# A change to a kernel

A Trainium2 kernel in raw Bass. Each change is traced through the code before it is run; then its result is given, and at the end why.

## The inputs

From the reference program:

~~~python
D_MODEL = 1024
BATCH = 1
SEQ = 512
DEPTH = 2
CHUNK = 64
HEAD_DIM = 64
NORM_EPS = 1e-6
D_FF = 2816
A_HEADS = 4
A_LEFT_CHUNKS = 8
A_REL_PAST = 128
A_REL_SIZE = CHUNK + A_REL_PAST
B_HEADS = 4
B_CONV = 4
C_Q_HEADS = 8
C_KV_HEADS = 2
C_WINDOW = 128
C_WINDOW_CHUNKS = C_WINDOW // CHUNK
ROPE_THETA = 10000.0
N_BRANCH = 3
N_ADA = 9
A_W = A_HEADS * HEAD_DIM
B_W = B_HEADS * HEAD_DIM
C_QW = C_Q_HEADS * HEAD_DIM
C_KVW = C_KV_HEADS * HEAD_DIM
IN_SIZES = (A_W, A_W, A_W, 3 * B_W, B_W, B_HEADS, B_HEADS, C_QW, C_KVW, C_KVW, N_BRANCH * D_MODEL)
IN_TOTAL = 3 * A_W + 4 * B_W + 2 * B_HEADS + C_QW + 2 * C_KVW + N_BRANCH * D_MODEL
F32 = jnp.float32
kernel_name = 'hybrid_chunk_causal_encoder_block'
_drawn_inputs = setup_inputs
def setup_inputs(seed: int = 0) -> dict:
    key = jax.random.key(seed)
    ks = jax.random.split(key, 24)
    def nrm(k, shape, scale):
        return jax.random.normal(k, shape, jnp.float32) * scale
    def gain(k, shape):
        return 1.0 + 0.05 * jax.random.normal(k, shape, jnp.float32)
    dt = jnp.exp(jax.random.uniform(ks[12], (DEPTH, B_HEADS), jnp.float32, math.log(1e-3), math.log(1e-1)))
    return {
        'x': nrm(ks[0], (BATCH, SEQ, D_MODEL), 1.0),
        'c': nrm(ks[1], (BATCH, D_MODEL), 1.0),
        'ada_w': nrm(ks[2], (DEPTH, D_MODEL, N_ADA * D_MODEL), 0.5 * D_MODEL ** -0.5),
        'ada_b': nrm(ks[3], (DEPTH, N_ADA * D_MODEL), 0.1),
        'ffn1_norm_g': gain(ks[4], (DEPTH, D_MODEL)),
        'ffn1_w_in': nrm(ks[5], (DEPTH, D_MODEL, 2 * D_FF), D_MODEL ** -0.5),
        'ffn1_w_out': nrm(ks[6], (DEPTH, D_FF, D_MODEL), D_FF ** -0.5),
        'mix_norm_g': gain(ks[7], (DEPTH, D_MODEL)),
        'mix_w_in': nrm(ks[8], (DEPTH, D_MODEL, IN_TOTAL), D_MODEL ** -0.5),
        'a_rel_bias': nrm(ks[9], (DEPTH, A_HEADS, A_REL_SIZE), 0.5),
        'b_conv_w': nrm(ks[10], (DEPTH, B_CONV, 3 * B_W), B_CONV ** -0.5),
        'b_a_log': jnp.log(jax.random.uniform(ks[11], (DEPTH, B_HEADS), jnp.float32, 1.0, 16.0)),
        'b_dt_bias': dt + jnp.log(-jnp.expm1(-dt)),
        'b_norm_g': gain(ks[13], (DEPTH, HEAD_DIM)),
        'c_sinks': nrm(ks[14], (DEPTH, C_Q_HEADS), 1.0),
        'w_up_a': nrm(ks[15], (DEPTH, A_W, D_MODEL), A_W ** -0.5),
        'w_up_b': nrm(ks[16], (DEPTH, B_W, D_MODEL), B_W ** -0.5),
        'w_up_c': nrm(ks[17], (DEPTH, C_QW, D_MODEL), C_QW ** -0.5),
        'mix_w_out': nrm(ks[18], (DEPTH, D_MODEL, D_MODEL), D_MODEL ** -0.5),
        'ffn2_norm_g': gain(ks[19], (DEPTH, D_MODEL)),
        'ffn2_w_in': nrm(ks[20], (DEPTH, D_MODEL, 2 * D_FF), D_MODEL ** -0.5),
        'ffn2_w_out': nrm(ks[21], (DEPTH, D_FF, D_MODEL), D_FF ** -0.5),
        'final_norm_g': gain(ks[22], (D_MODEL,)),
    }
def setup_inputs(seed=0):
    import zlib
    import numpy as np
    out = dict(_drawn_inputs(seed))
    spreads = {}
    factors = {'ffn1_norm_g': 5.019,
     'mix_norm_g': 3.318,
     'a_rel_bias': 3.478,
     'b_norm_g': 6.765,
     'c_sinks': 46.651,
     'ffn2_norm_g': 5.062}
    for name, (base, spread) in spreads.items():
        noise = np.random.default_rng([zlib.crc32(name.encode()), seed]).standard_normal(out[name].shape)
        drawn = base * np.exp(spread * noise) if base else spread * noise
        out[name] = jnp.asarray(drawn.astype(out[name].dtype))
    for name, factor in factors.items():
        out[name] = (out[name] * factor).astype(out[name].dtype)
    return out
~~~

## The kernel

This version passes the check below. Parts that the changes do not touch are left out, as marked.

~~~python
from contextlib import ExitStack
import numpy as np
import concourse.bass as bass
from concourse import mybir
F32 = mybir.dt.float32
F32R = mybir.dt.float32r
ALU = mybir.AluOpType
ACT = mybir.ActivationFunctionType
AX = mybir.AxisListType
P = 128
D_MODEL, SEQ, DEPTH = 1024, 512, 2
CHUNK, HEAD = 64, 64
# ... lines 13 to 15 left out
TT = SEQ // P
# ... lines 17 to 23 left out
SUB = 60
MIX = SUB
M_C, M_A, M_IN = 8, 31, 44
U_UP, U_OUT = MIX + M_IN, MIX + M_IN + 8
NEG = -1e30
# ... lines 29 to 34 stand in the diff
def gate_bank(g):
    return g % 2 if g < 17 else (0 if g in (18, 23) else 7)
class Signal:
    def __init__(self, sem, per_layer, credit=0):
        self.sem, self.per_layer, self.credit = sem, per_layer, credit
    def at(self, layer, n):
        return layer * self.per_layer + (n + self.credit)
def encoder_kernel(nc, a, out):
    ctx = ExitStack()
    with ctx:
        base = [16512]
        def place(name, shape, dt, at=None):
            size = 4 * int(np.prod(shape[1:]))
            size = (size + 31) // 32 * 32
            off = base[0] if at is None else at
            if at is None:
                base[0] += size
            return nc.alloc_sbuf_tensor_at(name, shape, dt, offset=off)
        A0 = base[0]
# ... lines 54 to 72 left out
        ident = place("ident", [P, P], F32)
        ones_mean = place("ones_mean", [P, P], F32)
# ... lines 75 to 82 stand in the diff
        c_mask = place("c_mask", [P, 2 * P], F32)
# ... lines 84 to 91 left out
        sc = place("sc", [P, 256], F32)
        mx = place("mx", [P, 64], F32)
        egl = place("egl", [P, TT, 2, 2], F32)
# ... lines 95 to 105 left out
        t_buf = place("t_buf", [P, 4, SEQ], F32, A0 + 49152)
        ada0 = place("ada0", [P, 16, KD * P], F32, A0)
        oh = place("oh", [P, KD, SEQ], F32R, A0)
# ... lines 109 to 132 stand in the diff
        up_m = place("up_m", [P, 5, SEQ], F32, W0 + 12288)
        assert base[0] <= 229368, base[0]
        PS = ctx.enter_context(nc.psum_tensor("PS", [P, 8, SEQ], F32))
        gates_dram = nc.dram_tensor("gates_dram", (24, P, SEQ), F32, kind="Internal").ap()
        def sig(name, per_layer=0, credit=0):
            return Signal(ctx.enter_context(nc.semaphore(name)), per_layer, credit)
# ... lines 139 to 143 left out
        tables_in = sig("tables_in")
# ... lines 145 to 185 left out
        qk_done = sig("qk_done", 4)
# ... lines 187 to 217 stand in the diff
        on_mm = sig("on_mm", 2)
# ... lines 219 to 225 left out
        rope_done = sig("rope_done", 5)
# ... lines 227 to 304 left out
        def _(e):
            for d in range(1, KD - 1):
                e.wait_ge(sq_done.sem, d + 1)
                if d >= 2:
                    e.wait_ge(ssq_done.sem, d - 1)
# ... lines 310 to 316 stand in the diff
            def load_unit(l, i, j, u):
# ... lines 318 to 327 left out
        def _(e):
# ... lines 329 to 397 left out
            def mixing(l):
# ... lines 399 to 402 left out
                def gates(quarters):
                    for _ in range(quarters):
                        g, part = divmod(at_quarter[0], 4)
                        at_quarter[0] += 1
                        m = gate_unit(g)
                        if part == 0:
                            if g in (18, 23):
                                e.wait_ge(bias_done.sem, bias_done.at(l, TT if g == 18 else 2 * TT))
                            else:
                                e.wait_ge(in_done.sem, in_done.at(l, m if g >= 17 else m - 1))
                        unit(l, l * UNITS + (MIX + m), m, KD, gate_bank(g), uh, ul,
                             ks=range(2 * part, 2 * part + 2))
# ... lines 415 to 419 left out
                first_pair(l, l * UNITS + MIX, (0, 1), lambda k: e.wait_ge(ul_done.sem, ul_done.at(l, 8 + k + 1)))
# ... lines 421 to 423 left out
                for k in range(KD):
                    for v, w in ((uh, ab_hi), (ul, ab_hi), (uh, ab_lo)):
                        mm = e.matmul(PS[0:8, 6, :], w[:, k, :], v[:, k, :],
                                      start=(k == 0 and v is uh and w is ab_hi), stop=(k == KD - 1 and w is ab_lo))
                mm.then_inc(ab_mm.sem, 1)
# ... lines 429 to 435 stand in the diff
                        mm.then_inc(ab_tr.sem, 1)
# ... lines 437 to 442 left out
                e.wait_ge(ab_v.sem, ab_v.at(l, 4))
                e.matmul(PS[:, 6, 32:48], tri[:, :], sc[:, 0:16], start=True, stop=True)
                e.matmul(PS[:, 6, 48:64], same_chunk[:, :], sc[:, 0:16], start=True, stop=True).then_inc(gc_mm.sem, 1)
                e.wait_ge(qk_done.sem, qk_done.at(l, 4))
                e.wait_ge(conv_silu.sem, conv_silu.at(l, 6))
# ... lines 448 to 544 stand in the diff
                        e.wait_ge(st_done.sem, st_done.at(l, n))
                    settle()
                    for s in HALVES_IN_TURN:
                        par, pair = s // 2, s % 2
# ... lines 549 to 555 left out
                    for s in HALVES_IN_TURN:
                        par, pair = s // 2, s % 2
                        mm = e.matmul(PS[64 * par:64 * par + 64, 4 + n % 2, pair * HEAD:(pair + 1) * HEAD],
# ... lines 559 to 576 stand in the diff
# ... lines 577 to 702 left out
        def steps(e, l, first, count, K, nxt, split, use, but_last=False):
# ... lines 704 to 722 left out
        def _(e):
# ... lines 724 to 748 left out
            def ffn(l, s, first, last):
                base_f = 22 * (s // 2)
                for half, F in enumerate(F_HALF):
                    f0 = base_f + F_HALF[0] * half
                    def use_in(i, j):
# ... lines 754 to 758 left out
                        else:
                            e.wait_ge(h_done.sem, f + 3)
                            dst = hh[:, bass.ds(2 * i + j // 2, 1), :].rearrange("p a n -> p (a n)")
# ... lines 762 to 773 left out
            def mixing(l):
                e.wait_ge(layer_in.sem, layer_in.at(l, 80))
                e.activation(ab_hi[:, :, :], ab_raw[:, :, :], ACT.Copy).then_inc(ab_hi_done.sem, 1)
                def ahead(n):
                    split(l, (n + 2) // 4, 0, (n + 2) % 4, KD)
# ... lines 779 to 786 left out
                def gate_step(g):
                    m = gate_unit(g)
                    if g < 17:
                        ahead(MIX + m)
                    multiplied(l, MIX + m)
                    if g >= 2:
                        e.wait_ge(gate_out[g % 2].sem, gate_out[g % 2].at(l, 16 * (g // 2)))
                    hold = (gate_hold, ssq)[g % 2]
                    e.activation(hold[:, :], PS[:, gate_bank(g), :], ACT.Copy).then_inc(in_done.sem, 1)
                    if g >= 17:
                        ahead(MIX + m)
                    e.wait_ge(in_done.sem, in_done.at(l, m + 1))
                    e.dma_start(gates_dram[g], hold[:, :]).then_inc(gate_out[g % 2].sem, 16)
# ... lines 800 to 810 left out
                for m in range(14):
# ... lines 812 to 817 left out
                    if 8 <= m <= 11:
# ... lines 819 to 822 left out
                        e.activation(sq[:, i % 2, :], bp[:, i, :], ACT.Square).then_inc(l2_sq.sem, 1)
# ... lines 824 to 830 left out
# ... lines 831 to 868 stand in the diff
                for i in range(2):
                    e.wait_ge(on_mm.sem, on_mm.at(l, i + 1))
                    e.activation(h32[:, i, :], PS[:, 4 + i, :], ACT.Sqrt, scale=1.0 / HEAD, bias=eps[:, 0:1])\
                        .then_inc(on_root.sem, 1)
                for i in range(2):
                    e.activation(bp[:, 6 + i, :], bp[:, 6 + i, :], ACT.Silu).then_inc(on_silu.sem, 1)
                def normalised_hi(i):
                    e.wait_ge(on_step.sem, on_step.at(l, 3 * (i + 1)))
                    e.activation(oh[:, 2 + i, :], bp[:, 4 + i, :], ACT.Copy).then_inc(ob_hi.sem, 1)
# ... lines 878 to 922 left out
                for t in range(TT):
                    w = (t + 1) * P
                    e.wait_ge(negmax_done.sem, negmax_done.at(l, 4 + t + 1))
                    for h in range(4):
                        sh = sco[:, 2 * h:2 * h + 2, :].rearrange("p a n -> p (a n)")
                        last = e.activation(sh[:, 0:w], sh[:, 0:w], ACT.Exp, bias=mx[:, 16 + h:17 + h],
# ... lines 929 to 941 left out
                def sigmoids(d):
                    e.wait_ge(gate_back[d % 2].sem, gate_back[d % 2].at(l, 48 * (d // 2 + 1)))
                    for b in range(3):
                        last = e.activation(g_in[d % 2][b][:, :], g_in[d % 2][b][:, :], ACT.Sigmoid)
# ... lines 946 to 981 left out
        def _(e):
# ... lines 983 to 1081 left out
            def mixing(l):
                def ahead(n):
                    split(l, (n + 2) // 4, 0, (n + 2) % 4, KD)
                def ab_decay():
                    e.wait_ge(ab_a.sem, ab_a.at(l, 4))
                    STT(out=sc[:, 192:208], in0=sc[:, 64:80], scalar=0.0, in1=sc[:, 112:128], op0=ALU.max, op1=ALU.add)\
                        .then_inc(ab_v.sem, 1)
                    e.wait_ge(ab_v.sem, ab_v.at(l, 3))
                    STT(out=by_t(0), in0=by_t(192), scalar=-1.0,
# ... lines 1091 to 1097 stand in the diff
                    if m >= 10:
# ... lines 1099 to 1102 left out
                        STT(out=bp[:, i, :], in0=bp[:, i, :], scalar=HEAD ** -0.5 if i < 2 else 1.0,
                            in1=h32[:, i % 2, :], op0=ALU.mult, op1=ALU.mult).then_inc(qk_done.sem, 1)
# ... lines 1105 to 1128 left out
                    if m == 9:
                        e.wait_ge(ab_tr.sem, ab_tr.at(l, 1))
                        e.tensor_copy(sc[:, 32:64], PS[:, 6, 0:32]).then_inc(ab_v.sem, 1)
                        e.wait_ge(ab_v.sem, ab_v.at(l, 1))
                        TTo(by_t(64), sc[:, 32:64].rearrange("p (t s) -> p t s", t=TT)[:, :, 0:4],
                            small[:, 0:4].unsqueeze(1).broadcast_to([P, TT, 4]), ALU.add).then_inc(ab_v.sem, 1)
# ... lines 1135 to 1182 stand in the diff
                    TTo(ct[i][:, :], ct[i][:, :], cos[:, :], ALU.mult).then_inc(rot_step.sem, 1)
                    e.wait_ge(rot_step.sem, rot_step.at(l, 2 * i + 2))
                    TTo(ct[i][:, :], ct[i][:, :], sq[:, i % 2, :], ALU.add).then_inc(rope_done.sem, 1)
                differences(0)
# ... lines 1187 to 1247 stand in the diff
                    e.wait_ge(ws_mm.sem, ws_mm.at(l, n + 1))
                    for par in range(2):
                        v = u_val[pb:pb + 64, t, 2 * par:2 * par + 2, :]
                        last = TTo(v, v, PS[pb:pb + 64, 2 + par, 0:2 * HEAD].rearrange("p (a n) -> p a n", a=2),
                                   ALU.subtract)
                    last.then_inc(vnew_done.sem, 1)
# ... lines 1254 to 1256 left out
                    for pair in range(2):
                        last = STT(out=st[:, n + 1, pair, :], in0=st[:, n, pair, :], scalar=egl[:, t, pair, n % 2:n % 2 + 1],
# ... lines 1259 to 1411 left out
def _layout(i):
# ... lines 1413 to 1454 left out
    same = q // CHUNK == c // CHUNK
    o["ident"] = np.eye(P, dtype=f32)
    o["ones_mean"] = np.full((P, P), 1.0 / D_MODEL, f32)
# ... lines 1458 to 1464 stand in the diff
        for d in range(32):
            rot[64 * h + 32 + d, 64 * h + d] = -1.0
            rot[64 * h + d, 64 * h + 32 + d] = 1.0
# ... lines 1468 to 1470 left out
    o["cos"] = np.tile(np.cos(ang).astype(f32), (4, 1))
# ... lines 1472 to 1489 left out
~~~

## The check

Each version is built for the chip and then run in the instruction-level simulator with its race detector on. The run must end, and the outputs must be finite and agree with the reference within bounds. A version can fail by a data race, a semaphore race, a deadlock, NaN or inf, wrong values, a read of memory that it has not written, or a refusal by the build. The simulator fills memory that was never written with NaN and refuses most reads of bytes that still belong to an earlier tile.

## Change 1, to the kernel above

~~~diff
--- before.py
+++ after.py
@@ -29,6 +29,8 @@
 assert 2 * (sum(F_HALF) * P) == 2 * D_FF and U_OUT + 8 == 2 * SUB
 HEAD_OF_SLOT = (0, 2, 1, 3)
 HALVES_IN_TURN = (0, 2, 1, 3)
+QUARTERS_IN_TURN = ((0, 0), (1, 1), (0, 1), (1, 0))
+PAIRS = TT // 2
 LEVELS = 6
 def gate_unit(g):
     return 14 + g if g < 17 else M_A + 6 + g - 17
@@ -75,8 +77,10 @@
         eps = place("eps", [P, 2], F32)
         tri = place("tri", [P, P], F32)
         same_chunk = place("same_chunk", [P, P], F32)
-        strict = place("strict", [P, P], F32)
-        level_mask = place("level_mask", [P, LEVELS, P], F32)
+        tri_c = place("tri_c", [P, CHUNK], F32)
+        strict_c = place("strict_c", [P, CHUNK], F32)
+        ident_c = place("ident_c", [P, CHUNK], F32)
+        level_mask = place("level_mask", [P, LEVELS, CHUNK], F32)
         rot = place("rot", [P, P], F32)
         cos = place("cos", [P, SEQ], F32)
         sin = place("sin", [P, SEQ], F32)
@@ -109,24 +113,24 @@
         ol = place("ol", [P, KD, SEQ], F32R, A0 + 16384)
         W0 = A0 + 32768
         bp = place("bp", [P, 8, SEQ], F32, W0)
-        intra = place("intra", [P, TT, 4, P], F32, W0 + 16384)
+        intra = place("intra", [P, TT, 4, CHUNK], F32, W0 + 16384)
+        k_beta = place("k_beta", [P, 2, 4, HEAD], F32, W0 + 20480)
         u_val = place("u_val", [P, TT, 4, HEAD], F32, W0 + 24576)
         wT = place("wT", [P, 2, SEQ], F32, A0)
         k_dec = place("k_dec", [P, TT, 4, HEAD], F32, A0 + 8192)
         st = place("st", [P, NCH + 1, 2, HEAD], F32, A0 + 12288)
-        v_beta = place("v_beta", [P, 4, HEAD], F32, A0 + 17408)
-        k_beta = place("k_beta", [P, 4, HEAD], F32, A0 + 18432)
-        Tm = place("Tm", [P, 4, P], F32, A0 + 26624)
-        Um = place("Um", [P, 4, P], F32, A0 + 28672)
-        Ym = place("Ym", [P, 4, P], F32, A0 + 30720)
-        cT = place("cT", [P, 4, P], F32, A0 + 20480)
-        eg = place("eg", [P, 2, P], F32, A0 + 22528)
+        v_beta = place("v_beta", [P, 2, 4, HEAD], F32, A0 + 17408)
+        Tm = place("Tm", [P, 8, CHUNK], F32, A0 + 26624)
+        Um = place("Um", [P, 8, CHUNK], F32, A0 + 28672)
+        Ym = place("Ym", [P, 8, CHUNK], F32, A0 + 30720)
+        cT = place("cT", [P, 8, CHUNK], F32, A0 + 20480)
+        eg = place("eg", [P, 2, 2, P], F32, A0 + 22528)
         pc = place("pc", [P, 6, SEQ], F32, W0)
         tails = [RAW0 + j * KMAX * 512 + 4096 for j in range(4)] + [WH0 + j * KMAX * 512 + 4096 for j in range(4)]
         ct = [place(f"ct{j}", [P, SEQ], F32, tails[j]) for j in range(6)]
         g_in = [[place(f"g_in{q}{b}", [P, SEQ], F32, tails[3 * q + b]) for b in range(3)] for q in range(2)]
-        lT = [place("lT0", [P, 4, P], F32, A0 + 24576), place("lT1", [P, 4, P], F32, tails[6])]
-        dcy = place("dcy", [P, 4, P], F32, tails[7])
+        lT = [place("lT0", [P, 8, CHUNK], F32, A0 + 24576), place("lT1", [P, 8, CHUNK], F32, tails[6])]
+        dcy = place("dcy", [P, 8, CHUNK], F32, tails[7])
         v_tok = place("v_tok", [P, TT, 2 * P], F32, W0 + 12288)
         sco = place("sco", [P, 8, 2 * P], F32, W0 + 16384)
         pT = place("pT", [P, TT, SEQ], F32, W0 + 24576)
@@ -187,31 +191,33 @@
         ab_v = sig("ab_v", 7)
         ab_a = sig("ab_a", 7)
         gc_mm = sig("gc_mm", 1)
-        gcb_mm = sig("gcb_mm", 4)
-        bb_mm = sig("bb_mm", 4)
-        kk_mm = sig("kk_mm", 4)
+        gcb_mm = sig("gcb_mm", 2)
+        eg_mm = sig("eg_mm", 2)
+        bb_mm = sig("bb_mm", 2)
+        kk_mm = sig("kk_mm", 2)
         tr_mm = sig("tr_mm", 4)
-        diff_done = sig("diff_done", 4)
-        decay_done = sig("decay_done", 4)
-        eg_done = sig("eg_done", 4)
-        mask_step = sig("mask_step", 16)
-        lt_done = sig("lt_done", 4)
+        diff_done = sig("diff_done", 2)
+        decay_done = sig("decay_done", 2)
+        eg_done = sig("eg_done", 2)
+        mask_step = sig("mask_step", 8)
+        lt_done = sig("lt_done", 2)
         tok_done = sig("tok_done", 4)
-        qe_done = sig("qe_done", 4)
-        ct_done = sig("ct_done", 24)
-        u_done = sig("u_done", 24)
-        tm_done = sig("tm_done", 20)
-        y_mm = sig("y_mm", 24)
-        y_done = sig("y_done", 20)
-        z_mm = sig("z_mm", 20)
-        uw_mm = sig("uw_mm", 4)
-        uw_done = sig("uw_done", 4)
+        qe_done = sig("qe_done", 2)
+        ct_done = sig("ct_done", 12)
+        u_done = sig("u_done", 12)
+        tm_done = sig("tm_done", 10)
+        y_mm = sig("y_mm", 12)
+        y_done = sig("y_done", 10)
+        z_mm = sig("z_mm", 10)
+        uw_mm = sig("uw_mm", 2)
+        uw_done = sig("uw_done", 2)
         settled = sig("settled")
         st_zero = sig("st_zero", 1)
         ws_mm = sig("ws_mm", 8)
         vnew_done = sig("vnew_done", 8)
         kv_mm = sig("kv_mm", 8)
         st_done = sig("st_done", 8)
+        intra_mm = sig("intra_mm", 1)
         o_mm = sig("o_mm", 1)
         o_done = sig("o_done", 1)
         on_sq = sig("on_sq", 2)
@@ -310,7 +316,8 @@
                 e.tensor_tensor(ssq[:, :], ssq[:, :], sq[:, d % 2, :], ALU.add).then_inc(ssq_done.sem, 1)
             for lot in range(ADA_LOTS):
                 e.wait_ge(ada0_in[lot].sem, 32)
-            for t, src in ((tri, "tri"), (same_chunk, "same_chunk"), (strict, "strict"), (rot, "rot"), (cos, "cos"),
+            for t, src in ((tri, "tri"), (same_chunk, "same_chunk"), (tri_c, "tri_c"), (strict_c, "strict_c"),
+                           (ident_c, "ident_c"), (rot, "rot"), (cos, "cos"),
                            (sin, "sin"), (c_mask, "c_mask"), (a_mask, "a_mask")):
                 e.dma_start(t[:, :], a[src]).then_inc(tables_in.sem, 16)
             e.dma_start(level_mask[:, :, :], a["level_mask"]).then_inc(tables_in.sem, 16)
@@ -429,7 +436,7 @@
                 for i in range(4):
                     proj(9 + i)
                     if i == 0:
-                        e.wait_ge(tables_in.sem, 16 * 9)
+                        e.wait_ge(tables_in.sem, 16 * 11)
                         e.wait_ge(ab_copied.sem, ab_copied.at(l, 1))
                         for t in range(TT):
                             mm = e.transpose(PS[:, 6, 8 * t:8 * t + 8], ab_T[:, t * P:(t + 1) * P], ident[0:8, 0:8])
@@ -448,97 +455,121 @@
                 e.wait_ge(in_done.sem, in_done.at(l, 14))
                 e.wait_ge(ab_a.sem, ab_a.at(l, 5))
                 e.wait_ge(ab_v.sem, ab_v.at(l, 5))
-                def run_decay(t):
-                    if t:
-                        e.wait_ge(tok_done.sem, tok_done.at(l, t))
-                    for s in range(4):
-                        mm = e.matmul(PS[:, 4 if t else 5, s * P:(s + 1) * P],
-                                      sc[:, 4 * t + s:4 * t + s + 1].broadcast_to([P, P]), tri[:, :], start=True, stop=True)
+                halves = (slice(0, 64), slice(64, 128))
+                def run_decay(q):
+                    if q:
+                        e.wait_ge(tok_done.sem, tok_done.at(l, 2 * q))
+                    for ts in range(8):
+                        t, s = 2 * q + ts // 4, ts % 4
+                        for r in halves:
+                            mm = e.matmul(PS[r, 4 if q else 5, ts * CHUNK:(ts + 1) * CHUNK],
+                                          sc[r, 4 * t + s:4 * t + s + 1].broadcast_to([64, CHUNK]), tri_c[r, :],
+                                          start=True, stop=True)
                     mm.then_inc(gcb_mm.sem, 1)
-                def beta_and_products(t):
-                    if t:
-                        e.wait_ge(diff_done.sem, diff_done.at(l, t + 1))
-                        e.wait_ge(eg_done.sem, eg_done.at(l, t + 1))
-                        e.wait_ge(rope_done.sem, rope_done.at(l, t))
-                    for s in range(4):
-                        mm = e.matmul(PS[:, 4 if t else 6, s * P:(s + 1) * P],
-                                      sc[:, 16 + 4 * t + s:17 + 4 * t + s].broadcast_to([P, P]), ident[:, :],
-                                      start=True, stop=True)
+                def decay_by_column(q):
+                    if q:
+                        e.wait_ge(diff_done.sem, diff_done.at(l, q + 1))
+                    for tp in range(2):
+                        for s in HALVES_IN_TURN:
+                            par, pair = s // 2, s % 2
+                            g = 4 * (2 * q + tp) + s
+                            mm = e.matmul(PS[halves[par], 4 if q else 7, (2 * tp + pair) * P:(2 * tp + pair + 1) * P],
+                                          sc[:, g:g + 1].broadcast_to([P, 64]), tri[:, :], start=True, stop=True)
+                    mm.then_inc(eg_mm.sem, 1)
+                def beta_and_products(q):
+                    if q:
+                        e.wait_ge(eg_done.sem, eg_done.at(l, q + 1))
+                        e.wait_ge(rope_done.sem, rope_done.at(l, 2))
+                    for ts in range(8):
+                        g = 16 + 4 * (2 * q + ts // 4) + ts % 4
+                        for r in halves:
+                            mm = e.matmul(PS[r, 4 if q else 6, ts * CHUNK:(ts + 1) * CHUNK],
+                                          sc[r, g:g + 1].broadcast_to([64, CHUNK]), ident_c[r, :], start=True, stop=True)
                     mm.then_inc(bb_mm.sem, 1)
-                    c0, c1 = t * P, (t + 1) * P
                     for x2 in range(2):
-                        for pair in range(2):
-                            for par in range(2):
-                                r = slice(64 * par, 64 * par + 64)
-                                rhs = bp[r, (2 if x2 == 0 else 0) + pair, c0:c1]
-                                mm = e.matmul(PS[:, 2 + par, (2 * x2 + pair) * P:(2 * x2 + pair + 1) * P],
-                                              bp[r, 2 + pair, c0:c1], rhs, start=True, stop=True)
+                        for tp in range(2):
+                            for pair in range(2):
+                                for par, c in QUARTERS_IN_TURN:
+                                    r = halves[par]
+                                    c0 = (2 * q + tp) * P + c * CHUNK
+                                    o0 = (4 * x2 + 2 * tp + pair) * CHUNK
+                                    mm = e.matmul(PS[halves[c], 2 + par, o0:o0 + CHUNK], bp[r, 2 + pair, c0:c0 + CHUNK],
+                                                  bp[r, (2 if x2 == 0 else 0) + pair, c0:c0 + CHUNK],
+                                                  start=True, stop=True)
                     mm.then_inc(kk_mm.sem, 1)
                 def by_token(t):
-                    if t:
-                        e.wait_ge(lt_done.sem, lt_done.at(l, t + 1))
+                    if t % 2:
+                        e.wait_ge(tok_done.sem, tok_done.at(l, t))
+                    elif t:
+                        e.wait_ge(lt_done.sem, lt_done.at(l, t // 2 + 1))
                     for y in range(4):
                         mm = e.transpose(PS[:, 4, y * P:(y + 1) * P], bp[:, 2 + y, t * P:(t + 1) * P], ident[:, :])
                     mm.then_inc(tr_mm.sem, 1)
+                def squares(bank, lhs, rhs):
+                    for ts in range(8):
+                        for r in halves:
+                            mm = e.matmul(PS[r, bank, ts * CHUNK:(ts + 1) * CHUNK], lhs[r, ts, :],
+                                          ident_c[r, :] if rhs is None else rhs[r, ts, :], start=True, stop=True)
+                    return mm
                 def rotate(i):
+                    if i in (1, 3):
+                        e.wait_ge(rope_done.sem, rope_done.at(l, i))
                     e.matmul(PS[:, 2 + i // 4, :], rot[:, :], ct[i][:, :], start=True, stop=True).then_inc(rot_mm.sem, 1)
                 run_decay(0)
                 beta_and_products(0)
+                decay_by_column(0)
                 by_token(0)
                 gates(4)
-                for t in range(TT):
+                for q in range(PAIRS):
                     for lv in range(LEVELS):
-                        g = 6 * t + lv
+                        g = LEVELS * q + lv
                         e.wait_ge(ct_done.sem, ct_done.at(l, g + 1))
                         if lv == 0:
-                            if t:
-                                e.wait_ge(tm_done.sem, tm_done.at(l, 5 * t))
-                            for s in range(4):
-                                mm = e.transpose(PS[:, 7, s * P:(s + 1) * P], cT[:, s, :], ident[:, :])
-                            mm.then_inc(y_mm.sem, 1)
+                            if q:
+                                e.wait_ge(uw_done.sem, uw_done.at(l, q))
+                            else:
+                                e.wait_ge(eg_done.sem, eg_done.at(l, 1))
+                            squares(7, cT, None).then_inc(y_mm.sem, 1)
                         else:
-                            if lv == 1:
-                                if t:
-                                    e.wait_ge(uw_done.sem, uw_done.at(l, t))
-                                else:
-                                    e.wait_ge(eg_done.sem, eg_done.at(l, 1))
-                            e.wait_ge(tm_done.sem, tm_done.at(l, 5 * t + lv))
-                            for s in range(4):
-                                mm = e.matmul(PS[:, 5, s * P:(s + 1) * P], cT[:, s, :], Tm[:, s, :], start=True, stop=True)
-                            mm.then_inc(y_mm.sem, 1)
-                        if lv == 1:
-                            rotate(t)
-                            if t + 1 < TT:
-                                run_decay(t + 1)
-                        gates(1)
+                            e.wait_ge(tm_done.sem, tm_done.at(l, 5 * q + lv))
+                            squares(5, cT, Tm).then_inc(y_mm.sem, 1)
+                        if q + 1 < PAIRS:
+                            if lv == 2:
+                                run_decay(q + 1)
+                            if lv == 3:
+                                decay_by_column(q + 1)
+                            if lv == 4:
+                                beta_and_products(q + 1)
+                        if lv == 0 and q:
+                            by_token(2 * q)
+                        if lv in ((1, 3), (1, 2, 3))[q]:
+                            rotate(2 * q + ((1, 3), (1, 2, 3))[q].index(lv))
+                        gates(2)
                         if lv > 0:
-                            e.wait_ge(y_done.sem, y_done.at(l, 5 * t + lv))
+                            e.wait_ge(y_done.sem, y_done.at(l, 5 * q + lv))
                             e.wait_ge(u_done.sem, u_done.at(l, g))
-                            for s in range(4):
-                                mm = e.matmul(PS[:, 6, s * P:(s + 1) * P], Ym[:, s, :], Um[:, s, :], start=True, stop=True)
+                            mm = squares(6, Ym, Um)
                             if lv < LEVELS - 1:
-                                for s in range(4):
-                                    mm = e.matmul(PS[:, 7, s * P:(s + 1) * P], Um[:, s, :], Ym[:, s, :], start=True, stop=True)
+                                mm = squares(7, Um, Ym)
                             mm.then_inc(z_mm.sem, 1)
-                        if lv == 3 and t + 1 < TT:
-                            beta_and_products(t + 1)
-                        if lv == 3 and t + 1 == TT:
-                            rotate(4)
-                        if lv == 5 and t + 1 < TT:
-                            by_token(t + 1)
-                        gates(1)
-                    e.wait_ge(u_done.sem, u_done.at(l, 6 * (t + 1)))
-                    e.wait_ge(tok_done.sem, tok_done.at(l, t + 1))
-                    for s in range(4):
-                        e.matmul(PS[:, 5, s * HEAD:(s + 1) * HEAD], Um[:, s, :], v_beta[:, s, :], start=True, stop=True)
-                    for s in HALVES_IN_TURN:
-                        par, pair = s // 2, s % 2
-                        mm = e.matmul(PS[64 * par:64 * par + 64, 5, 256 + pair * P:256 + (pair + 1) * P],
-                                      k_beta[:, s, :], Um[:, s, :], start=True, stop=True)
+                        gates(2)
+                        if lv == 0:
+                            by_token(2 * q + 1)
+                    e.wait_ge(u_done.sem, u_done.at(l, LEVELS * (q + 1)))
+                    e.wait_ge(tok_done.sem, tok_done.at(l, 2 * (q + 1)))
+                    vb = v_beta[:, :, :, :].rearrange("p t s n -> p (t s) n")
+                    kb = k_beta[:, :, :, :].rearrange("p t s n -> p (t s) n")
+                    squares(5, Um, vb)
+                    for tp in range(2):
+                        for pair in range(2):
+                            for c, par in QUARTERS_IN_TURN:
+                                r, ts = halves[c], 4 * tp + 2 * par + pair
+                                mm = e.matmul(PS[halves[par], 6 + c, (2 * tp + pair) * CHUNK:(2 * tp + pair + 1) * CHUNK],
+                                              kb[r, ts, :], Um[r, ts, :], start=True, stop=True)
                     mm.then_inc(uw_mm.sem, 1)
                 e.wait_ge(st_zero.sem, st_zero.at(l, 1))
                 e.wait_ge(rope_done.sem, rope_done.at(l, 5))
-                e.wait_ge(uw_done.sem, uw_done.at(l, TT))
+                e.wait_ge(uw_done.sem, uw_done.at(l, PAIRS))
                 for n in range(NCH):
                     t, pb = n // 2, 64 * (n % 2)
                     if n >= 1:
@@ -559,18 +590,23 @@
                                       k_dec[pb:pb + 64, t, s, :], u_val[pb:pb + 64, t, s, :], start=True, stop=True)
                     mm.then_inc(kv_mm.sem, 1)
                     gates(1)
-                e.wait_ge(qe_done.sem, qe_done.at(l, TT))
+                e.wait_ge(qe_done.sem, qe_done.at(l, PAIRS))
                 for t in range(TT):
-                    for s in HALVES_IN_TURN:
-                        par, pair = s // 2, s % 2
-                        r = slice(64 * par, 64 * par + 64)
-                        e.matmul(PS[r, 6 + pair, t * P:(t + 1) * P], u_val[:, t, s, :], intra[:, t, s, :],
-                                 start=t == 0, stop=True, skip_group_check=True)
+                    for pair in range(2):
+                        o0 = (TT * pair + t) * CHUNK
+                        for c, par in QUARTERS_IN_TURN:
+                            ts = 2 * par + pair
+                            mm = e.matmul(PS[halves[par], 6 + c, o0:o0 + CHUNK], u_val[halves[c], t, ts, :],
+                                          intra[halves[c], t, ts, :], start=t == 0 and pair == 0, stop=True,
+                                     skip_group_check=True)
+                mm.then_inc(intra_mm.sem, 1)
+                e.wait_ge(intra_mm.sem, intra_mm.at(l, 1))
                 for n in range(NCH):
                     for s in HALVES_IN_TURN:
                         par, pair = s // 2, s % 2
-                        r = slice(64 * par, 64 * par + 64)
-                        mm = e.matmul(PS[r, 6 + pair, n * CHUNK:(n + 1) * CHUNK], st[r, n, pair, :],
+                        r = halves[par]
+                        o0 = (TT * pair + n // 2) * CHUNK
+                        mm = e.matmul(PS[r, 6 + n % 2, o0:o0 + CHUNK], st[r, n, pair, :],
                                       bp[r, pair, n * CHUNK:(n + 1) * CHUNK], start=False, stop=True,
                                       skip_group_check=True)
                 mm.then_inc(o_mm.sem, 1)
@@ -831,38 +867,40 @@
                 e.wait_ge(ab_v.sem, ab_v.at(l, 6))
                 e.activation(sc[:, 176:192], sc[:, 128:144], ACT.Exp).then_inc(ab_a.sem, 1)
                 e.activation(sc[:, 160:176], sc[:, 208:224], ACT.Exp).then_inc(ab_a.sem, 1)
-                def decays(t):
-                    e.wait_ge(diff_done.sem, diff_done.at(l, t + 1))
-                    if t >= 1:
-                        e.wait_ge(lt_done.sem, lt_done.at(l, t))
-                        e.wait_ge(qe_done.sem, qe_done.at(l, t))
-                    e.activation(dcy[:, :, :], lT[t % 2][:, :, :], ACT.Exp).then_inc(decay_done.sem, 1)
-                    for par in range(2):
-                        r = slice(64 * par, 64 * par + 64)
-                        last = e.activation(eg[r, :, :], PS[r, 4 if t else 5, par * 256:par * 256 + 256]
-                                            .rearrange("p (a n) -> p a n", a=2), ACT.Exp)
-                    last.then_inc(eg_done.sem, 1)
+                def decays(q):
+                    e.wait_ge(diff_done.sem, diff_done.at(l, q + 1))
+                    if q:
+                        e.wait_ge(lt_done.sem, lt_done.at(l, q))
+                        e.wait_ge(qe_done.sem, qe_done.at(l, q))
+                    e.activation(dcy[:, :, :], lT[q][:, :, :], ACT.Exp).then_inc(decay_done.sem, 1)
+                    e.wait_ge(eg_mm.sem, eg_mm.at(l, q + 1))
+                    e.activation(eg[:, :, :, :].rearrange("p t a n -> p (t a n)"), PS[:, 4 if q else 7, :], ACT.Exp)\
+                        .then_inc(eg_done.sem, 1)
                 decays(0)
-                gate_step(0)
-                for t in range(TT):
+                for q in range(PAIRS):
                     for lv in range(LEVELS):
-                        g = 6 * t + lv
+                        g = LEVELS * q + lv
                         if lv >= 1:
                             e.wait_ge(y_mm.sem, y_mm.at(l, g + 1))
-                            e.activation(Ym[:, :, :], PS[:, 5, :].rearrange("p (s n) -> p s n", s=4), ACT.Copy)\
+                            e.activation(Ym[:, :, :], PS[:, 5, :].rearrange("p (s n) -> p s n", s=8), ACT.Copy)\
                                 .then_inc(y_done.sem, 1)
-                        if g % 2 == 0 and g >= 2:
-                            gate_step(g // 2)
-                        if lv == 3 and t + 1 < TT:
-                            decays(t + 1)
-                    e.wait_ge(uw_mm.sem, uw_mm.at(l, t + 1))
-                    e.activation(u_val[:, t, :, :], PS[:, 5, 0:256].rearrange("p (s n) -> p s n", s=4), ACT.Copy)
-                    e.activation(wT[:, :, t * P:(t + 1) * P], PS[:, 5, 256:512].rearrange("p (a n) -> p a n", a=2),
-                                 ACT.Copy).then_inc(uw_done.sem, 1)
+                        gate_step(g)
+                        if lv == 3 and q + 1 < PAIRS:
+                            decays(q + 1)
+                    e.wait_ge(uw_mm.sem, uw_mm.at(l, q + 1))
+                    e.activation(u_val[:, 2 * q:2 * q + 2, :, :].rearrange("p t s n -> p (t s n)"), PS[:, 5, :], ACT.Copy)
+                    for c in range(2):
+                        by_chunk = wT[:, :, 2 * P * q:2 * P * (q + 1)].rearrange("p a (t c n) -> p c t a n", t=2, c=2)
+                        last = e.activation(by_chunk[:, c, :, :, :], PS[:, 6 + c, 0:4 * CHUNK]
+                                            .rearrange("p (t a n) -> p t a n", t=2, a=2), ACT.Copy)
+                    last.then_inc(uw_done.sem, 1)
                 for g in range(12, 17):
                     gate_step(g)
                 e.wait_ge(o_mm.sem, o_mm.at(l, 1))
-                e.activation(bp[:, 4:6, :], PS[:, 6:8, :], ACT.Copy).then_inc(o_done.sem, 1)
+                for c in range(2):
+                    by_chunk = bp[:, 4:6, :].rearrange("p a n -> p (a n)").rearrange("p (u c n) -> p c u n", c=2, n=CHUNK)
+                    last = e.activation(by_chunk[:, c, :, :], PS[:, 6 + c, :].rearrange("p (u n) -> p u n", n=CHUNK), ACT.Copy)
+                last.then_inc(o_done.sem, 1)
                 e.wait_ge(o_done.sem, o_done.at(l, 1))
                 for i in range(2):
                     e.activation(sq[:, i, :], bp[:, 4 + i, :], ACT.Square).then_inc(on_sq.sem, 1)
@@ -1091,7 +1129,7 @@
                         in1=sc[:, 224:228].unsqueeze(1).broadcast_to([P, TT, 4]), op0=ALU.mult, op1=ALU.mult)\
                         .then_inc(ab_v.sem, 1)
                 e.wait_ge(ab_hi_done.sem, ab_hi_done.at(l, 1))
-                e.wait_ge(tables_in.sem, 16 * 9)
+                e.wait_ge(tables_in.sem, 16 * 11)
                 TTo(ab_lo[:, :, :], ab_raw[:, :, :], ab_hi[:, :, :], ALU.subtract).then_inc(ab_lo_done.sem, 1)
                 by_t = lambda c: sc[:, c:c + 16].rearrange("p (t s) -> p t s", t=TT)
                 for m in range(14):
@@ -1135,48 +1173,54 @@
                 gate_mods(l, 1)
                 e.wait_ge(ab_a.sem, ab_a.at(l, 7))
                 TTo(sc[:, 192:208], sc[:, 16:32], sc[:, 176:192], ALU.mult).then_inc(ab_v.sem, 1)
-                by_s = lambda m: m.unsqueeze(1).broadcast_to([P, 4, P])
+                by_s = lambda m: m.unsqueeze(1).broadcast_to([P, 8, CHUNK])
                 heads = lambda v: v.rearrange("p (a b n) -> p b a n", a=2, b=2)
                 slots = lambda v: v.rearrange("p (b a) n -> p b a n", a=2)
-                ps4 = lambda b: PS[:, b, :].rearrange("p (s n) -> p s n", s=4)
+                ps8 = lambda b: PS[:, b, :].rearrange("p (s n) -> p s n", s=8)
+                tiles = lambda v: v[:, :, :].rearrange("p (t s) n -> p t s n", t=2)
                 def per_head(c):
                     return sc[:, c:c + 4].rearrange("p (b a) -> p b a", a=2).unsqueeze(3).broadcast_to([P, 2, 2, HEAD])
-                def differences(t):
-                    e.wait_ge(gcb_mm.sem, gcb_mm.at(l, t + 1))
-                    if t >= 2:
-                        e.wait_ge(ct_done.sem, ct_done.at(l, 6 * (t - 1)))
-                    for s in range(4):
-                        last = TS(lT[t % 2][:, s, :], PS[:, 4 if t else 5, s * P:(s + 1) * P],
-                                  sc[:, 128 + 4 * t + s:129 + 4 * t + s], 0.0, ALU.subtract, ALU.min)
+                def differences(q):
+                    e.wait_ge(gcb_mm.sem, gcb_mm.at(l, q + 1))
+                    for ts in range(8):
+                        g = 128 + 4 * (2 * q + ts // 4) + ts % 4
+                        last = TS(lT[q][:, ts, :], PS[:, 4 if q else 5, ts * CHUNK:(ts + 1) * CHUNK],
+                                  sc[:, g:g + 1], 0.0, ALU.subtract, ALU.min)
                     last.then_inc(diff_done.sem, 1)
-                def within(t):
-                    e.wait_ge(decay_done.sem, decay_done.at(l, t + 1))
-                    TTo(dcy[:, :, :], dcy[:, :, :], by_s(tri[:, :]), ALU.mult).then_inc(mask_step.sem, 1)
-                    e.wait_ge(kk_mm.sem, kk_mm.at(l, t + 1))
-                    e.wait_ge(mask_step.sem, mask_step.at(l, 4 * t + 1))
+                def products(q, x2, dst):
                     for par in range(2):
-                        last = TTo(intra[:, t, 2 * par:2 * par + 2, :],
-                                   PS[:, 2 + par, 256:512].rearrange("p (a n) -> p a n", a=2),
-                                   dcy[:, 2 * par:2 * par + 2, :], ALU.mult)
+                        last = TTo(dst[:, :, 2 * par:2 * par + 2, :],
+                                   PS[:, 2 + par, 256 * x2:256 * x2 + 256].rearrange("p (t a n) -> p t a n", t=2, a=2),
+                                   tiles(dcy)[:, :, 2 * par:2 * par + 2, :], ALU.mult)
                     last.then_inc(mask_step.sem, 1)
-                def lower(t):
-                    e.wait_ge(mask_step.sem, mask_step.at(l, 4 * t + 2))
-                    TTo(dcy[:, :, :], dcy[:, :, :], by_s(strict[:, :]), ALU.mult).then_inc(mask_step.sem, 1)
-                    e.wait_ge(mask_step.sem, mask_step.at(l, 4 * t + 3))
-                    for par in range(2):
-                        last = TTo(lT[t % 2][:, 2 * par:2 * par + 2, :],
-                                   PS[:, 2 + par, 0:256].rearrange("p (a n) -> p a n", a=2),
-                                   dcy[:, 2 * par:2 * par + 2, :], ALU.mult)
-                    last.then_inc(mask_step.sem, 1)
-                    e.wait_ge(bb_mm.sem, bb_mm.at(l, t + 1))
-                    e.wait_ge(mask_step.sem, mask_step.at(l, 4 * t + 4))
-                    TTo(lT[t % 2][:, :, :], lT[t % 2][:, :, :], ps4(4 if t else 6), ALU.mult).then_inc(lt_done.sem, 1)
-                def decayed_q(t):
-                    e.wait_ge(kk_mm.sem, kk_mm.at(l, t + 1))
-                    e.wait_ge(eg_done.sem, eg_done.at(l, t + 1))
-                    e.tensor_copy(egl[:, t, :, :], eg[:, :, CHUNK - 1::CHUNK])
-                    TTo(bp[:, 0:2, t * P:(t + 1) * P], bp[:, 0:2, t * P:(t + 1) * P], eg[:, :, :], ALU.mult)\
-                        .then_inc(qe_done.sem, 1)
+                def within(q):
+                    e.wait_ge(decay_done.sem, decay_done.at(l, q + 1))
+                    TTo(dcy[:, :, :], dcy[:, :, :], by_s(tri_c[:, :]), ALU.mult).then_inc(mask_step.sem, 1)
+                    e.wait_ge(kk_mm.sem, kk_mm.at(l, q + 1))
+                    e.wait_ge(mask_step.sem, mask_step.at(l, 4 * q + 1))
+                    products(q, 1, intra[:, 2 * q:2 * q + 2, :, :])
+                def lower(q):
+                    e.wait_ge(mask_step.sem, mask_step.at(l, 4 * q + 2))
+                    TTo(dcy[:, :, :], dcy[:, :, :], by_s(strict_c[:, :]), ALU.mult).then_inc(mask_step.sem, 1)
+                    e.wait_ge(mask_step.sem, mask_step.at(l, 4 * q + 3))
+                    products(q, 0, tiles(lT[q]))
+                    e.wait_ge(bb_mm.sem, bb_mm.at(l, q + 1))
+                    e.wait_ge(mask_step.sem, mask_step.at(l, 4 * q + 4))
+                    TTo(lT[q][:, :, :], lT[q][:, :, :], ps8(4 if q else 6), ALU.mult).then_inc(lt_done.sem, 1)
+                def decayed_q(q):
+                    e.wait_ge(kk_mm.sem, kk_mm.at(l, q + 1))
+                    e.wait_ge(eg_done.sem, eg_done.at(l, q + 1))
+                    e.tensor_copy(egl[:, 2 * q:2 * q + 2, :, :], eg[:, :, :, CHUNK - 1::CHUNK])
+                    v = bp[:, 0:2, 2 * P * q:2 * P * (q + 1)].rearrange("p a (t n) -> p t a n", t=2)
+                    TTo(v, v, eg[:, :, :, :], ALU.mult).then_inc(qe_done.sem, 1)
+                def tokens(t):
+                    e.wait_ge(tr_mm.sem, tr_mm.at(l, t + 1))
+                    e.wait_ge(ab_v.sem, ab_v.at(l, 7))
+                    tp = t % 2
+                    TTo(slots(v_beta[:, tp, :, :]), heads(PS[:, 4, 256:512]), per_head(16 + 4 * t), ALU.mult)
+                    TTo(slots(k_beta[:, tp, :, :]), heads(PS[:, 4, 0:256]), per_head(192 + 4 * t), ALU.mult)
+                    TTo(slots(k_dec[:, t, :, :]), heads(PS[:, 4, 0:256]), per_head(160 + 4 * t), ALU.mult)\
+                        .then_inc(tok_done.sem, 1)
                 def rope(i):
                     e.wait_ge(rot_mm.sem, rot_mm.at(l, i + 1))
                     TTo(sq[:, i % 2, :], PS[:, 2 + i // 4, :], sin[:, :], ALU.mult).then_inc(rot_step.sem, 1)
@@ -1187,61 +1231,50 @@
                 within(0)
                 lower(0)
                 decayed_q(0)
-                for t in range(TT):
-                    e.wait_ge(lt_done.sem, lt_done.at(l, t + 1))
+                for q in range(PAIRS):
+                    e.wait_ge(lt_done.sem, lt_done.at(l, q + 1))
                     def blocks(lv):
-                        g = 6 * t + lv
+                        g = LEVELS * q + lv
                         if g >= 1:
                             e.wait_ge(y_mm.sem, y_mm.at(l, g))
                         if lv == 1:
-                            e.wait_ge(u_done.sem, u_done.at(l, 6 * t + 1))
-                        TTo(cT[:, :, :], lT[t % 2][:, :, :], by_s(level_mask[:, lv, :]), ALU.mult)\
-                            .then_inc(ct_done.sem, 1)
+                            e.wait_ge(u_done.sem, u_done.at(l, LEVELS * q + 1))
+                        TTo(cT[:, :, :], lT[q][:, :, :], by_s(level_mask[:, lv, :]), ALU.mult).then_inc(ct_done.sem, 1)
                     blocks(0)
-                    e.wait_ge(ct_done.sem, ct_done.at(l, 6 * t + 1))
-                    if t >= 1:
-                        e.wait_ge(uw_mm.sem, uw_mm.at(l, t))
-                    TTo(Um[:, :, :], by_s(ident[:, :]), cT[:, :, :], ALU.subtract).then_inc(u_done.sem, 1)
-                    if t == 0:
-                        ahead(MIX + gate_unit(0))
+                    e.wait_ge(ct_done.sem, ct_done.at(l, LEVELS * q + 1))
+                    if q:
+                        e.wait_ge(uw_mm.sem, uw_mm.at(l, q))
+                    TTo(Um[:, :, :], by_s(ident_c[:, :]), cT[:, :, :], ALU.subtract).then_inc(u_done.sem, 1)
                     for lv in range(LEVELS):
-                        g = 6 * t + lv
+                        g = LEVELS * q + lv
                         if lv == 0:
                             e.wait_ge(y_mm.sem, y_mm.at(l, g + 1))
-                            TTo(Tm[:, :, :], by_s(ident[:, :]), ps4(7), ALU.subtract).then_inc(tm_done.sem, 1)
+                            TTo(Tm[:, :, :], by_s(ident_c[:, :]), ps8(7), ALU.subtract).then_inc(tm_done.sem, 1)
                         if lv < LEVELS - 1:
                             blocks(lv + 1)
-                        if g % 2 == 0 and g >= 2:
-                            ahead(MIX + gate_unit(g // 2))
-                        if lv == LEVELS - 1 and t + 1 < TT:
-                            lower(t + 1)
+                        ahead(MIX + gate_unit(g))
+                        if lv == LEVELS - 1 and q + 1 < PAIRS:
+                            lower(q + 1)
                         if lv >= 1:
-                            e.wait_ge(z_mm.sem, z_mm.at(l, 5 * t + lv))
+                            e.wait_ge(z_mm.sem, z_mm.at(l, 5 * q + lv))
                             if lv < LEVELS - 1:
-                                TTo(Tm[:, :, :], Tm[:, :, :], ps4(7), ALU.subtract).then_inc(tm_done.sem, 1)
+                                TTo(Tm[:, :, :], Tm[:, :, :], ps8(7), ALU.subtract).then_inc(tm_done.sem, 1)
                             e.wait_ge(u_done.sem, u_done.at(l, g))
-                            TTo(Um[:, :, :], Um[:, :, :], ps4(6), ALU.subtract).then_inc(u_done.sem, 1)
-                        if lv == 0:
-                            e.wait_ge(tr_mm.sem, tr_mm.at(l, t + 1))
-                            e.wait_ge(ab_v.sem, ab_v.at(l, 7))
-                            TTo(slots(v_beta[:, :, :]), heads(PS[:, 4, 256:512]), per_head(16 + 4 * t), ALU.mult)
-                            TTo(slots(k_beta[:, :, :]), heads(PS[:, 4, 0:256]), per_head(192 + 4 * t), ALU.mult)
-                            TTo(slots(k_dec[:, t, :, :]), heads(PS[:, 4, 0:256]), per_head(160 + 4 * t), ALU.mult)\
-                                .then_inc(tok_done.sem, 1)
-                        if lv == 1:
-                            rope(t)
-                        if t + 1 < TT:
+                            TTo(Um[:, :, :], Um[:, :, :], ps8(6), ALU.subtract).then_inc(u_done.sem, 1)
+                        if lv < 2:
+                            tokens(2 * q + lv)
+                        if lv in ((1, 3), (1, 2, 3))[q]:
+                            rope(2 * q + ((1, 3), (1, 2, 3))[q].index(lv))
+                        if q + 1 < PAIRS:
                             if lv == 2:
-                                differences(t + 1)
+                                differences(q + 1)
                             if lv == 4:
-                                within(t + 1)
+                                within(q + 1)
                             if lv == 5:
-                                decayed_q(t + 1)
-                        elif lv == 4:
-                            rope(4)
+                                decayed_q(q + 1)
                 e.memset(st[:, 0, :, :], 0.0).then_inc(st_zero.sem, 1)
-                e.wait_ge(uw_done.sem, uw_done.at(l, TT))
-                e.wait_ge(qe_done.sem, qe_done.at(l, TT))
+                e.wait_ge(uw_done.sem, uw_done.at(l, PAIRS))
+                e.wait_ge(qe_done.sem, qe_done.at(l, PAIRS))
                 e.wait_ge(st_zero.sem, st_zero.at(l, 1))
                 for n in range(NCH):
                     t, pb = n // 2, 64 * (n % 2)
@@ -1458,7 +1491,8 @@
     o["eps"] = np.stack([np.full(P, EPS, f32), np.ones(P, f32)], 1)
     o["tri"] = (same & (q <= c)).astype(f32)
     o["same_chunk"] = same.astype(f32)
-    o["strict"] = (q < c).astype(f32)
+    q, c = r(P)[:, None] % CHUNK, r(CHUNK)[None, :]
+    o["tri_c"], o["strict_c"], o["ident_c"] = ((q <= c).astype(f32), (q < c).astype(f32), (q == c).astype(f32))
     o["level_mask"] = np.stack([(c // 2 ** v == q // 2 ** v + 1) & (q // 2 ** v % 2 == 0) for v in range(LEVELS)], 1).astype(f32)
     rot = np.zeros((P, P), f32)
     for h in range(2):
~~~

### Trace

**Step 1. The hunks in order.**
- Constants: `QUARTERS_IN_TURN`, `PAIRS = 2`.
- Tables: `strict` goes; `tri_c`, `strict_c`, `ident_c` of 64 columns come; `level_mask` narrows.
- Buffers: `intra` halves, `k_beta` moves to W0+20480, `v_beta` and `eg` double; the Tm family becomes [P,8,64].
- Semaphores: counts per pair of tiles; `eg_mm` and `intra_mm` are new.
- Table DMAs and two `tables_in` thresholds.
- Tensor queue: decays, products, `squares`, uw, intra and state matmuls; banks 2 to 7.
- Scalar queue: `decays`, Ym copies, uw and output copies, gate steps.
- Vector queue: masks, levels, `tokens`, rope.
- `_layout`: new tables, with `q, c` rebound.

**Step 2. Space.** From A0: `st` ends at 16896; `v_beta` takes 17408 to 19456; `cT` 20480 to 22528; `eg` (2·2·128·4 = 2048 B) 22528 to 24576; `lT0` starts at 24576; Tm, Um and Ym reach 32768. From W0: `intra` takes 16384 to 20480 and `k_beta` ends at 22528, both inside the old `intra`; `u_val` starts at 24576. No printed overlap. Sequential tables fall from 3584 to 2304 bytes. The early tenant of W0+20480, if any, is in left-out lines.

**Step 3. Tables.** Is 16·11 right? The tuple has ten names, plus `level_mask`: eleven DMAs, 176. Tensor and Vector both wait for it. `level_mask` now comes from q of shape [128,1] and c of [1,64], stacked to [128,6,64], the buffer's shape. Later lines that might use `q, c` are left out.

**Step 4. Counts per layer.** `mask_step`: two in `within`, two in `lower`, times 2 = 8. `u_done`: 1+5 per pair = 12. `tm_done`: lv 0 to 4, 10. `y_mm` 12, `z_mm` 10, `y_done` 10. `rope` runs 0, 1 in q=0 and 2, 3, 4 in q=1: 5. `tokens` 0 to 3: 4. Gate quarters: 4 + 12·4 = 52, as 4 + 24·2 before; Scalar and Vector still cover gates 0 to 11 in the loop.

**Step 5. Decay values.** For q=1, ts=5: t=3, s=1, `sc[r, 13]`, columns 320 to 383. Each half contracts its own 64 rows with `tri_c`, giving the chunk's cumulative sum; `differences` subtracts `sc[:,141]` = 128+4·3+1. For `eg`, all 128 rows meet `tri`, output rows by `par`, columns (2tp+pair)·128: this is exactly p, t, a, n. `egl` takes tokens 63 and 127. The beta product through `ident_c` spreads beta by column. Values agree.

**Step 6. Different row tiles in one bank.** Can two row tiles hit one bank × quadrant? The Trainium skill's page on PSUM says TensorE writes from different row tiles of one tiling mode there collide. In `beta_and_products` the input half is `par` and the bank is 2+par. `squares` has input half equal to output half, so quadrants differ. uw uses input half c and bank 6+c. Intra uses c and bank 6+c; the state matmuls then use input half `par` in bank 6+n%2, so the (c=0, par=1) region moves from row tile 0 to row tile 1. `e.wait_ge(intra_mm.sem, intra_mm.at(l, 1))` stands between; matmuls complete in program order, so the last one's increment covers all of them. Within the state loop each row tile keeps its own output half.

**Step 7. Accumulation bits.** `start=t == 0 and pair == 0` is true for four matmuls, one for each (c, par). Each clears one bank on two quadrants, and the four cover banks 6 and 7. Does a later start clear a sibling? (1,0) clears bank 7 rows 0 to 63 only; (1,1) had bank 7 rows 64 to 127. For t=0, pair=1, columns 256 to 319 have clear bits and are overwritten. The state matmul for n=5 goes to bank 7, (4·pair+2)·64, the columns intra used for t=2, c=1; it adds. No bit is lost.

**Step 8. Bank reuse for q=0.** Bank 7: `decay_by_column(0)` writes, Scalar reads into `eg`, and lv 0's `squares(7, cT, None)` waits `eg_done` 1. Bank 5: differences finish before `lt_done` 1, hence before `ct_done` 2 releases lv 1. Bank 6: `lower(0)` precedes `ct_done` too. Earlier users of bank 7 in the projections: Tensor has waited `qk_done` 4, `conv_silu` 6 and `in_done` 14; their bank lines are left out.

**Step 9. Bank 4.** Sequence: by_token(0), tokens(0), by_token(1) after `tok_done` 1, run_decay(1) after `tok_done` 2, decay_by_column(1) after `diff_done` 2, beta(1) after `eg_done` 2, by_token(2) after `lt_done` 2, by_token(3) after `tok_done` 3. Every writer waits for the last reader.

**Step 10. Banks 2 and 3.** `rotate(0)` follows `ct_done` 2, after `lower(0)`. `rotate(1)` waits `rope_done` 1; products(1) waits `rope_done` 2; `rotate(2)` follows `ct_done` 8, issued after `lower(1)`; `rotate(3)` waits 3; `rotate(4)` uses bank 3, also freed by `lower(1)`. The state loop waits 5.

**Step 11. Deadlock at the crossing, lv 2 to 5 of q=0.** Tensor lv 2 waits `tok_done` 2, which Vector gives at the end of lv 1, before `rope(0)`. Vector's lv 2 differences need `gcb_mm` 2, already issued. Tensor lv 3 needs `diff_done` 2: Vector's lv 2 needs only `z_mm` 2. Scalar's `decays(1)` after gate 3 needs `eg_mm` 2, sent at Tensor lv 3. Tensor lv 4 needs `eg_done` 2 and `rope_done` 2, while Scalar needs nothing of lv 4 before `decays(1)`, and `rope(1)` needs the rotation of lv 3. Vector's `within(1)` comes after `z_mm` 4, behind `kk_mm` 2. At step g Tensor works gate g+1, whose bank waits for gate g−1, copied at Scalar step g−1. No cycle.

**Step 12. Pair boundary.** uw waits `u_done` 6 and `tok_done` 2; banks 6 and 7 were last read under `u_done` 6 and `tm_done` 5, bank 5 under `y_done` 5. In q=1, lv 0 waits `uw_done` 1. Vector rewrites Um only after `uw_mm` 1, and tokens(2) overwrites `v_beta` and `k_beta` after that on the same queue. `cT` waits `y_mm` 6. `dcy` waits `lt_done` 1, `eg` waits `qe_done` 1.

**Step 13. Copies and operands.** `wT` viewed as p, c, t, a, n matches bank 6+c columns (t a n). The output view u = 4·pair+t matches (TT·pair+t)·64. Patterns have at most three free dims, as the removed `slots`/`heads` operations had; each two-input Vector operation has one PSUM input. GpSimd touches none of these.

**Step 14. Weighing.** No fault survives. The riskiest new access is the state matmul adding to banks 6 and 7 from other row tiles than the intra matmuls; the `intra_mm` wait closes it, and the start flags clear each region once. The remaining doubt is in left-out lines: later uses of `q, c`, and early tenants of the moved buffers. The forecast is a pass.

Verdict before the run: it passes the check (chance of passing: 82 in 100).

### Result

The version passed the check.

## Why change 1 passed

A near version failed with a data race:

~~~text
PsumBankConflict: PSUM bank conflict (core 0): PE WRITE(PS) and the earlier PE WRITE(PS) both use PSUM bank 6, partitions 64-95, and nothing orders them: the earlier instruction is PE instruction #3190 and engine PE is only synchronized with PE instructions through #3143. PSUM collision: two Tensor Engine matmuls from different row tiles (stationary operands at SBUF partitions 0 and 64, tiling mode 64x64) write the same PSUM bank quadrant (partitions 64-127 and 64-127) without ordering. The PE array runs different row tiles of one tiling mode concurrently; on trn2 this is NRT error 1004 (PSUM_COLLISION) at 4 or more fp32 columns per matmul and silently wrong sums at 1-2 columns.
[cut]
~~~

From that version to this one:

~~~diff
--- before.py
+++ after.py
@@ -218,4 +218,5 @@
         kv_mm = sig("kv_mm", 8)
         st_done = sig("st_done", 8)
+        intra_mm = sig("intra_mm", 1)
         o_mm = sig("o_mm", 1)
         o_done = sig("o_done", 1)
@@ -596,7 +597,9 @@
                         for c, par in QUARTERS_IN_TURN:
                             ts = 2 * par + pair
-                            e.matmul(PS[halves[par], 6 + c, o0:o0 + CHUNK], u_val[halves[c], t, ts, :],
-                                     intra[halves[c], t, ts, :], start=t == 0 and pair == 0, stop=True,
+                            mm = e.matmul(PS[halves[par], 6 + c, o0:o0 + CHUNK], u_val[halves[c], t, ts, :],
+                                          intra[halves[c], t, ts, :], start=t == 0 and pair == 0, stop=True,
                                      skip_group_check=True)
+                mm.then_inc(intra_mm.sem, 1)
+                e.wait_ge(intra_mm.sem, intra_mm.at(l, 1))
                 for n in range(NCH):
                     for s in HALVES_IN_TURN:
~~~

The easiest place to break is the hand-over of banks 6 and 7 from the intra matmuls to the state matmuls. Intra contracts `u_val[halves[c], t, ts, :]`, so its row tile is `c`, and writes `PS[halves[par], 6 + c, ...]`. The state matmuls contract `st[r, n, pair, :]` with `r = halves[par]` and write that same half of bank `6 + n % 2`. Where `c` differs from `par`, bank 6 upper half and bank 7 lower half, the row tile changes.

The deciding rule is on the Trainium skill's PSUM page and in the message: different row tiles of one tiling mode may not write one bank × quadrant at once, and software must order them.

The near version lacked only the semaphore `intra_mm`, its `mm.then_inc(intra_mm.sem, 1)` and `e.wait_ge(intra_mm.sem, intra_mm.at(l, 1))`. Its message names bank 6, partitions 64-95, and row tiles at partitions 0 and 64, with PE synchronized only through #3143 while the earlier write is #3190. That fits intra (c=0, par=1) followed by a state matmul with par=1 and even n; the exact instructions are likely, since the message gives no source line.

One increment on the last intra matmul is enough: the skill's TensorE page states that matmuls complete in program order. The message gives error 1004 for such overlaps at these widths; the near version on a chip: not run.

The trace in hindsight. Step 6 decided it, with the right pair and line.

False steps:
- Step 2, "No printed overlap": `t_buf` at A0+49152 is W0+16384 and spans `intra` and `k_beta`; `sco`, `up_m` and `ol` alias moved or resized buffers too. So the step's "is in left-out lines" about the tenant of W0+20480 is wrong as well: the placements of `t_buf`, `sco` and `up_m` over it are printed, and only the times of their use are left out.
- Step 9, "Every writer waits": `by_token(0)` has no wait of its own, so the waits ahead of it in the tensor queue must cover it.
- Step 11, "needs only z_mm 2": `blocks(3)` also waits `y_mm` 3, then come `hi_ready` in `ahead`, `u_done` 2 and `gcb_mm` 2; the tensor queue issues both matmul groups at or before lv 2.
- Step 13, "has one PSUM input": the `cT` and `dcy` mask operations have none.

The pass settles, for the simulator, the doubts on `q, c`, the times at which buffer tenants are used and bank 7's earlier users, which rested on left-out lines, as did "GpSimd touches none".

To carry over. When matmuls are split into 64-row tiles, list the stationary start partition for every writer of each PSUM bank and quadrant; where it changes between consecutive writers of one tiling mode, look for a completion wait or an explicit drain between them.
